# Tensor-engine split products: order of the three partial matmuls and separate waits for high and low halves in all projections

A Trainium2 kernel in raw Bass, reviewed for correctness before it was run.

## The reference

~~~python
import jax, jax.numpy as jnp
from jax import lax
import numpy as np
D_MODEL = 1024
BATCH = 1
SEQ = 512
DEPTH = 2
CHUNK = 64
CONV_W = 4
BR_W = 512
N_BRANCH = 3
DN_HEADS = 4
DN_DK = 128
DN_DV = 128
LRU_W = BR_W
LRU_BLOCKS = 8
LRU_BLK = LRU_W // LRU_BLOCKS
LRU_C = 8.0
LA_HEADS = 8
LA_HD = 64
LA_PAST = 8
LA_BAND = (LA_PAST + 1) * CHUNK
REL_CLIP = 128
MEM_LEN = 256
XA_HEADS = 4
XA_HD = D_MODEL // XA_HEADS
D_FF = 2816
ALPHA = (2 * DEPTH) ** 0.25
BETA = (8 * DEPTH) ** -0.25
LN_EPS = 1e-5
NORM_EPS = 1e-6
NEG_INF = -1e30
SPLITS = (DN_HEADS * DN_DK, DN_HEADS * DN_DK, DN_HEADS * DN_DV, DN_HEADS * DN_DV,
          DN_HEADS, DN_HEADS, LRU_W, LRU_W, LA_HEADS * LA_HD, LA_HEADS * LA_HD,
          LA_HEADS * LA_HD, N_BRANCH * D_MODEL)
N_IN = sum(SPLITS)
kernel_name = "hybrid_deltanet_rglru_chunkattn_deepnorm"
def layer_norm(x, g, b):
    xf = x.astype(jnp.float32)
    mu = xf.mean(-1, keepdims=True)
    var = jnp.square(xf - mu).mean(-1, keepdims=True)
    return ((xf - mu) * lax.rsqrt(var + LN_EPS) * g.astype(jnp.float32)
            + b.astype(jnp.float32)).astype(x.dtype)
def swiglu(x, w12, w3):
    g, u = jnp.split(x @ w12, 2, axis=-1)
    return (jax.nn.silu(g) * u) @ w3
def causal_dwconv(x, w):
    c = x.shape[-1]
    return lax.conv_general_dilated(
        x, w[:, None, :].astype(x.dtype), window_strides=(1,),
        padding=[(CONV_W - 1, 0)], dimension_numbers=('NWC', 'WIO', 'NWC'),
        feature_group_count=c)
def l2norm(t):
    return t * lax.rsqrt(jnp.sum(t * t, axis=-1, keepdims=True) + NORM_EPS)
def chunk_gated_delta(q, k, v, g, beta):
    b_, s_, h, dk = q.shape
    dv = v.shape[-1]
    n = s_ // CHUNK
    def chunks(t):
        t = t.reshape((b_, n, CHUNK, h) + t.shape[3:])
        return jnp.moveaxis(t, (1, 3), (0, 2))
    qc, kc, vc = chunks(q), chunks(k), chunks(v)
    G = jnp.cumsum(chunks(g), axis=-1)
    bc = chunks(beta)
    idx = jnp.arange(CHUNK)
    causal = idx[:, None] >= idx[None, :]
    decay = jnp.exp(jnp.where(causal, G[..., :, None] - G[..., None, :], -jnp.inf))
    kb = kc * bc[..., None]
    m = jnp.einsum('nbhid,nbhjd->nbhij', kb, kc) * decay
    m = jnp.where(idx[:, None] > idx[None, :], m, 0.0) + jnp.eye(CHUNK, dtype=m.dtype)
    rhs = jnp.concatenate([vc * bc[..., None], kb * jnp.exp(G)[..., None]], axis=-1)
    sol = lax.linalg.triangular_solve(m, rhs, left_side=True, lower=True,
                                      unit_diagonal=True)
    u, w = sol[..., :dv], sol[..., dv:]
    qk = jnp.einsum('nbhid,nbhjd->nbhij', qc, kc) * decay
    q_dec = qc * jnp.exp(G)[..., None]
    k_dec = kc * jnp.exp(G[..., -1:] - G)[..., None]
    g_last = jnp.exp(G[..., -1])
    def step(state, inp):
        qd, kd, u_i, w_i, qk_i, gl = inp
        v_new = u_i - jnp.einsum('bhck,bhkv->bhcv', w_i, state)
        o = (jnp.einsum('bhck,bhkv->bhcv', qd, state)
             + jnp.einsum('bhij,bhjv->bhiv', qk_i, v_new))
        state = state * gl[..., None, None] + jnp.einsum('bhck,bhcv->bhkv', kd, v_new)
        return state, o
    state0 = jnp.zeros((b_, h, dk, dv), jnp.float32)
    _, o = lax.scan(step, state0, (q_dec, k_dec, u, w, qk, g_last))
    return jnp.moveaxis(o, (0, 2), (1, 3)).reshape(b_, s_, h, dv)
def gated_deltanet(q, k, v, z, b, a, conv_w, a_log, dt_bias, norm_w):
    f32 = jnp.float32
    b_, s_ = q.shape[:2]
    qkv = jax.nn.silu(causal_dwconv(jnp.concatenate([q, k, v], axis=-1), conv_w))
    q, k, v = jnp.split(qkv.astype(f32), [DN_HEADS * DN_DK, 2 * DN_HEADS * DN_DK], axis=-1)
    q = l2norm(q.reshape(b_, s_, DN_HEADS, DN_DK)) * (DN_DK ** -0.5)
    k = l2norm(k.reshape(b_, s_, DN_HEADS, DN_DK))
    v = v.reshape(b_, s_, DN_HEADS, DN_DV)
    beta = jax.nn.sigmoid(b.astype(f32))
    g = -jnp.exp(a_log.astype(f32)) * jax.nn.softplus(a.astype(f32) + dt_bias.astype(f32))
    o = chunk_gated_delta(q, k, v, g, beta)
    zf = z.reshape(b_, s_, DN_HEADS, DN_DV).astype(f32)
    o = (o * lax.rsqrt(jnp.mean(o * o, axis=-1, keepdims=True) + NORM_EPS)
         * norm_w.astype(f32) * jax.nn.silu(zf))
    return o.reshape(b_, s_, DN_HEADS * DN_DV).astype(z.dtype)
def _lin_combine(e1, e2):
    a1, b1 = e1
    a2, b2 = e2
    return a1 * a2, a2 * b1 + b2
def rglru_branch(xb, gate_in, conv_w, conv_b, gate_w, gate_b, lam):
    f32 = jnp.float32
    b_, s_ = xb.shape[:2]
    xc = (causal_dwconv(xb, conv_w) + conv_b).astype(f32)
    blk = xc.reshape(b_, s_, LRU_BLOCKS, LRU_BLK)
    gates = jnp.einsum('bsnd,gnde->gbsne', blk, gate_w.astype(f32))
    gates = gates.reshape(2, b_, s_, LRU_W) + gate_b.astype(f32)[:, None, None, :]
    r = jax.nn.sigmoid(gates[0])
    i = jax.nn.sigmoid(gates[1])
    log_a = -LRU_C * r * jax.nn.softplus(-lam.astype(f32))
    a = jnp.exp(log_a)
    u = xc * i * jnp.sqrt(-jnp.expm1(2.0 * log_a))
    _, h = lax.associative_scan(_lin_combine, (a, u), axis=1)
    return (h * jax.nn.gelu(gate_in.astype(f32))).astype(xb.dtype)
def chunk_band_attention(q, k, v, rel_table):
    b_, s_ = q.shape[:2]
    n = s_ // CHUNK
    shp = (b_, n, CHUNK, LA_HEADS, LA_HD)
    q, k, v = q.reshape(shp), k.reshape(shp), v.reshape(shp)
    pad = ((0, 0), (LA_PAST, 0), (0, 0), (0, 0), (0, 0))
    kp, vp = jnp.pad(k, pad), jnp.pad(v, pad)
    kb = jnp.concatenate([kp[:, w:w + n] for w in range(LA_PAST + 1)], axis=2)
    vb = jnp.concatenate([vp[:, w:w + n] for w in range(LA_PAST + 1)], axis=2)
    s = jnp.einsum('bnqhd,bnkhd->bhnqk', q, kb,
                   preferred_element_type=jnp.float32) * (LA_HD ** -0.5)
    qi = jnp.arange(CHUNK)[:, None]
    kj = jnp.arange(LA_BAND)[None, :]
    rel = kj - LA_PAST * CHUNK - qi
    bias = rel_table.astype(jnp.float32)[:, jnp.clip(rel, -REL_CLIP, REL_CLIP) + REL_CLIP]
    valid = (jnp.arange(n)[:, None] - LA_PAST + kj // CHUNK) >= 0
    s = jnp.where(valid[None, None, :, None, :], s + bias[None, :, None], NEG_INF)
    p = jax.nn.softmax(s, axis=-1).astype(v.dtype)
    o = jnp.einsum('bhnqk,bnkhd->bnqhd', p, vb)
    return o.reshape(b_, s_, LA_HEADS * LA_HD)
def hybrid_mixer(x, w_in, dn_conv_w, dn_a_log, dn_dt_bias, dn_norm_w, lru_conv_w,
                 lru_conv_b, lru_gate_w, lru_gate_b, lru_lambda, la_rel_bias,
                 w_branch, w_out):
    b_, s_ = x.shape[:2]
    proj = x @ w_in
    (dq, dk, dv, dz, db, da, lx, lg, aq, ak, av, gl) = jnp.split(
        proj, np.cumsum(SPLITS)[:-1].tolist(), axis=-1)
    ya = gated_deltanet(dq, dk, dv, dz, db, da, dn_conv_w, dn_a_log, dn_dt_bias, dn_norm_w)
    yb = rglru_branch(lx, lg, lru_conv_w, lru_conv_b, lru_gate_w, lru_gate_b, lru_lambda)
    yc = chunk_band_attention(aq, ak, av, la_rel_bias)
    up = jnp.einsum('bsrc,rcd->bsrd', jnp.stack([ya, yb, yc], axis=2), w_branch)
    gates = jax.nn.sigmoid(gl.astype(jnp.float32)).reshape(b_, s_, N_BRANCH, D_MODEL)
    merged = jnp.sum(gates.astype(x.dtype) * up, axis=2)
    return merged @ w_out
def memory_cross_attention(x, mem, wq, wkv, wo):
    b_, s_ = x.shape[:2]
    q = (x @ wq).reshape(b_, s_, XA_HEADS, XA_HD)
    k, v = jnp.split(mem @ wkv, 2, axis=-1)
    k = k.reshape(b_, MEM_LEN, XA_HEADS, XA_HD)
    v = v.reshape(b_, MEM_LEN, XA_HEADS, XA_HD)
    s = jnp.einsum('bshd,bmhd->bhsm', q, k,
                   preferred_element_type=jnp.float32) * (XA_HD ** -0.5)
    p = jax.nn.softmax(s, axis=-1).astype(v.dtype)
    o = jnp.einsum('bhsm,bmhd->bshd', p, v).reshape(b_, s_, D_MODEL)
    return o @ wo
def setup_inputs(seed: int = 0) -> dict:
    key = jax.random.key(seed)
    ks = jax.random.split(key, 24)
    f32 = jnp.float32
    def nrm(k, shape, fan_in, scale=1.0):
        return jax.random.normal(k, shape, f32) * (scale * fan_in ** -0.5)
    x = jax.random.normal(ks[0], (BATCH, SEQ, D_MODEL), f32)
    mem = jax.random.normal(ks[1], (BATCH, MEM_LEN, D_MODEL), f32)
    ln_g = 1.0 + 0.02 * jax.random.normal(ks[2], (DEPTH, 4, D_MODEL), f32)
    ln_b = 0.02 * jax.random.normal(ks[3], (DEPTH, 4, D_MODEL), f32)
    ffn_w12 = nrm(ks[4], (DEPTH, 2, D_MODEL, 2 * D_FF), D_MODEL)
    ffn_w3 = nrm(ks[5], (DEPTH, 2, D_FF, D_MODEL), D_FF, BETA)
    mix_w_in = nrm(ks[6], (DEPTH, D_MODEL, N_IN), D_MODEL)
    dn_conv_w = nrm(ks[7], (DEPTH, CONV_W, 2 * DN_HEADS * DN_DK + DN_HEADS * DN_DV), CONV_W)
    dn_a_log = jnp.log(jax.random.uniform(ks[8], (DEPTH, DN_HEADS), f32, 1.0, 16.0))
    dt = jnp.exp(jax.random.uniform(ks[9], (DEPTH, DN_HEADS), f32,
                                    float(np.log(1e-3)), float(np.log(1e-1))))
    dn_dt_bias = dt + jnp.log(-jnp.expm1(-dt))
    dn_norm_w = 1.0 + 0.02 * jax.random.normal(ks[10], (DEPTH, DN_DV), f32)
    lru_conv_w = nrm(ks[11], (DEPTH, CONV_W, LRU_W), CONV_W)
    lru_conv_b = 0.01 * jax.random.normal(ks[12], (DEPTH, LRU_W), f32)
    lru_gate_w = nrm(ks[13], (DEPTH, 2, LRU_BLOCKS, LRU_BLK, LRU_BLK), LRU_BLK)
    lru_gate_b = 0.01 * jax.random.normal(ks[14], (DEPTH, 2, LRU_W), f32)
    a_c = jax.random.uniform(ks[15], (DEPTH, LRU_W), f32, 0.9, 0.999)
    a0 = a_c ** (1.0 / LRU_C)
    lru_lambda = jnp.log(a0) - jnp.log1p(-a0)
    la_rel_bias = 0.1 * jax.random.normal(ks[16], (DEPTH, LA_HEADS, 2 * REL_CLIP + 1), f32)
    w_branch = nrm(ks[17], (DEPTH, N_BRANCH, BR_W, D_MODEL), BR_W)
    mix_w_out = nrm(ks[18], (DEPTH, D_MODEL, D_MODEL), D_MODEL, BETA)
    xa_wq = nrm(ks[19], (DEPTH, D_MODEL, D_MODEL), D_MODEL)
    xa_wkv = nrm(ks[20], (DEPTH, D_MODEL, 2 * D_MODEL), D_MODEL)
    xa_wo = nrm(ks[21], (DEPTH, D_MODEL, D_MODEL), D_MODEL, BETA)
    return {"x": x, "mem": mem, "ln_g": ln_g, "ln_b": ln_b, "ffn_w12": ffn_w12,
            "ffn_w3": ffn_w3, "mix_w_in": mix_w_in, "dn_conv_w": dn_conv_w,
            "dn_a_log": dn_a_log, "dn_dt_bias": dn_dt_bias, "dn_norm_w": dn_norm_w,
            "lru_conv_w": lru_conv_w, "lru_conv_b": lru_conv_b, "lru_gate_w": lru_gate_w,
            "lru_gate_b": lru_gate_b, "lru_lambda": lru_lambda, "la_rel_bias": la_rel_bias,
            "w_branch": w_branch, "mix_w_out": mix_w_out, "xa_wq": xa_wq,
            "xa_wkv": xa_wkv, "xa_wo": xa_wo}
def reference(x, mem, ln_g, ln_b, ffn_w12, ffn_w3, mix_w_in, dn_conv_w, dn_a_log,
              dn_dt_bias, dn_norm_w, lru_conv_w, lru_conv_b, lru_gate_w, lru_gate_b,
              lru_lambda, la_rel_bias, w_branch, mix_w_out, xa_wq, xa_wkv, xa_wo):
    for l in range(DEPTH):
        x = layer_norm(ALPHA * x + 0.5 * swiglu(x, ffn_w12[l, 0], ffn_w3[l, 0]),
                       ln_g[l, 0], ln_b[l, 0])
        y = hybrid_mixer(x, mix_w_in[l], dn_conv_w[l], dn_a_log[l], dn_dt_bias[l],
                         dn_norm_w[l], lru_conv_w[l], lru_conv_b[l], lru_gate_w[l],
                         lru_gate_b[l], lru_lambda[l], la_rel_bias[l], w_branch[l],
                         mix_w_out[l])
        x = layer_norm(ALPHA * x + y, ln_g[l, 1], ln_b[l, 1])
        x = layer_norm(ALPHA * x + memory_cross_attention(x, mem, xa_wq[l], xa_wkv[l], xa_wo[l]),
                       ln_g[l, 2], ln_b[l, 2])
        x = layer_norm(ALPHA * x + 0.5 * swiglu(x, ffn_w12[l, 1], ffn_w3[l, 1]),
                       ln_g[l, 3], ln_b[l, 3])
    return x
_drawn_inputs = setup_inputs
def setup_inputs(seed=0):
    import zlib
    import numpy as np
    out = dict(_drawn_inputs(seed))
    spreads = {}
    factors = {'dn_norm_w': 8.0, 'lru_conv_b': 7.068, 'lru_gate_b': 64.0, 'la_rel_bias': 8.0}
    for name, (base, spread) in spreads.items():
        noise = np.random.default_rng([zlib.crc32(name.encode()), seed]).standard_normal(out[name].shape)
        drawn = base * np.exp(spread * noise) if base else spread * noise
        out[name] = __import__('jax').numpy.asarray(drawn.astype(out[name].dtype))
    for name, factor in factors.items():
        out[name] = (out[name] * factor).astype(out[name].dtype)
    return out
~~~

## The kernel before

This version passed the check below.

Parts that the change does not touch are left out, as marked.

~~~python
from contextlib import ExitStack, contextmanager
import numpy as np
import concourse.bass as bass
from concourse import mybir
F32 = mybir.dt.float32
F32R = mybir.dt.float32r
ALU = mybir.AluOpType
ACT = mybir.ActivationFunctionType
AX = mybir.AxisListType
P = 128
DEPTH = 2
SEQ = 512
DM = 1024
KD = DM // P
FF = 2816
KF = FF // P
BRW = 512
KB = BRW // P
NBR = 3
HA = 8
HDA = 64
HX = 4
MEM = 256
KM = MEM // P
HN = 4
CH = SEQ // P
REL = 128
ALPHA = (2 * DEPTH) ** 0.25
LN_EPS = 1e-5
NORM_EPS = 1e-6
NEG = -1e30
LRU_C = 8.0
LAYER_LINKS = 197
UNIT = 1024
SLOTS = 4
LEVELS = 7
PHASES = [("ffn_up0", 2 * KF, 2 * KF), ("ffn_down0", KD, 3 * KD), ("att_qk", 2 * KB, 2 * KB),
# ... lines 38 to 44 left out
TILES, UNITS = _t, _u
# ... lines 46 to 80 left out
MIXER = mixer_tiles()
MIXER_A = [sum(k[0] != "up" for k in MIXER[:t + 1]) for t in range(len(MIXER))]
MIXER_D = [sum(k[0] == "up" for k in MIXER[:t + 1]) for t in range(len(MIXER))]
INDEX = {k[:3]: t for t, k in enumerate(MIXER)}
PART = 2
FILL_LRU = 12
FILL_AHEAD = {(0, "norm_cols"): 10, (0, "k_spread"): 4, (0, "q_spread"): 2, (0, "kk"): 2, (0, "k_turned"): 2,
              (HN - 1, "rms_cols"): 2, (HN - 1, "o_spread"): 2}
FILL = {"v_turned": 1, "kq": 1, "inv0_turned": 1, "w": 1}
# ... lines 90 to 92 left out
PARTS = [(KB if k[0] == "up" else KD) // PART for k in MIXER]
PARTS_TO = [sum(PARTS[:t + 1]) for t in range(len(MIXER))]
FILL_END = PARTS_TO[INDEX["gate", 0, 1]]
# ... lines 96 to 100 left out
OWNER = {"ffn_up0": "d", "ffn_down0": "d", "att_qk": "a", "att_v": "a", "lru_x": "a", "lru_g": "a", "mixer": "both",
         "mix_out": "d", "mem_k": "a", "x_qa": "a", "mem_v": "a", "x_qb": "a", "x_out": "d",
         "ffn_up1": "d", "ffn_down1": "d"}
FREE_D, FREE_A = {}, {}
# ... lines 105 to 109 left out
FREED_D, FREED_A = _d, _a
P_LNG, P_LNB = 0, 4 * KD
P_CW = P_LNB + 4 * KD
P_LCW = P_CW + HN * 12
P_LCB = P_LCW + KB * 4
P_GB = P_LCB + KB
P_LAM = P_GB + 2 * KB
P_NW = P_LAM + KB
P_ALOG = P_NW + 1
P_DT = P_ALOG + 1
PAR = P_DT + 1
X_PARTS = 4
X_VALUES = {0: (0, 1, 2), 1: (3, 4, 5), 2: (6, 7)}
X_QUERIES = {3: [(0, 0), (0, 1), (0, 2)], 4: [(0, 3), (1, 0), (1, 1)], 5: [(1, 2), (1, 3)],
             6: [(2, 0), (2, 1)], 7: [(2, 2), (2, 3)], 8: [(3, 0), (3, 1)], 9: [(3, 2), (3, 3)]}
X_VALUES_OUT = 2
X_QUERY_OUT = {4: 0, 5: 1, 7: 2, 9: 3}
X_OUT_AHEAD = {11: [(0, 0)], 12: [(1, 0)], 13: [(0, 1)], 14: [(1, 1)], 15: [(0, 2), (1, 2)]}
X_AHEAD = 2
C_ID, C_CAUSAL, C_FLIP, C_LEVEL = 0, P, 2 * P, 3 * P
CONST = (3 + LEVELS) * P
# ... lines 131 to 201 left out
DN_PE = delta_steps(lambda n: only(n, "kk", "k_turned"), pe_beside, pe_core, pe_tail, lambda p: only(p, "rms_cols", "o_spread"))
DN_ACT = delta_steps(lambda n: only(n, "kg"), act_beside, act_core, act_tail, lambda p: [(HN, "std")] + only(p, "z_th", "y_hi"))
DN_DVE = delta_steps(lambda n: only(n, "m", "c0", "kd"), dve_beside, dve_core, dve_tail,
                     lambda p: [(HN, "rate")] + only(p, "z_gate", "o_normed", "y", "y_lo"))
CORE = {x for h in range(HN) for x in pe_core(h, lambda s: []) + pe_tail(h, [])}
LRU_BESIDE_DVE = ({4 * p + 5 + n: ("conv", p, n) for p in range(KB) for n in range(4)}
                  | {4 * p + 21 + n: ("g_arg", p, n) for p in range(KB) for n in range(2)}
                  | {4 * p + 24: ("g_gate", p, 0) for p in range(KB)})
LRU_BESIDE_ACT = {4 * p + 4: ("x", p) for p in range(KB)} | {4 * p + 20: ("g_sq", p) for p in range(KB)} | {
    4 * p + 23: ("g_th", p) for p in range(KB)}
LRU_BESIDE_END = 4 * (KB - 1) + 25
LRU_ACT = [(f"{x}{p}",) for p in range(KB) for x in ("g_sq", "g_th")]
LRU_ACT += [(f"{x}{p}",) for p in range(KB) for x in ("r", "i", "a", "s")]
LRU_ACT += [(f"q{p}",) for p in range(KB)] + [(f"y_hi{p}",) for p in range(KB)]
LRU_DVE = [(f"conv{p}",) for p in range(KB)] + [(f"{x}{p}",) for p in range(KB) for x in ("g_arg", "g_gate")]
LRU_DVE += [(f"{x}{p}",) for p in range(KB) for x in ("q", "xi")]
LRU_DVE += [(x,) for p in range(KB) for x in ([f"h{p}", f"y{p}"] + ([f"y_lo{p - 1}"] if p else []))] + [(f"y_lo{KB - 1}",)]
def trunk(nc, xT, memT, stream, par_d, ba_w_d, gate_w_d, table_d, const_d, ext_d, outT):
    with ExitStack() as ctx:
        def sem(name):
            return ctx.enter_context(nc.semaphore(name))
        def sb(name, shape, dt=F32, scope=ctx):
            return scope.enter_context(nc.sbuf_tensor(name, shape, dt))
# ... lines 225 to 244 left out
        with ExitStack() as ffn:
            hh = sb("hh", [P, KF, SEQ], F32R, ffn)
            hl = sb("hl", [P, KF, SEQ], F32R, ffn)
        with ExitStack() as mix:
            ych = sb("ych", [P, 2 * KB, SEQ], F32R, mix)
# ... lines 250 to 318 left out
        unit_loaded = [sem(f"unit_loaded{s}") for s in range(SLOTS)]
        hi_step, unit_split, unit_begun = sem("hi_step"), sem("unit_split"), sem("unit_begun")
        consts_set, waited_apart = sem("consts_set"), sem("waited_apart")
        acc_ready = Signal(sem("acc_ready"), TILES)
        freed_d = Signal(sem("freed_d"), FREED_D, start=4)
        freed_a = Signal(sem("freed_a"), FREED_A, start=4)
        silu_th = Signal(sem("silu_th"), 2 * KF)
        inner_hi = Signal(sem("inner_hi"), 2 * KF)
        inner_lo = Signal(sem("inner_lo"), 2 * KF)
        y_sq = Signal(sem("y_sq"), 4 * KD)
        y_added, sq_added = (Signal(sem(n), 4 * n_) for n, n_ in (("y_added", KD - 1), ("sq_added", KD - 2)))
# ... lines 330 to 332 left out
        centred, affine = Signal(sem("centred"), 4 * KD), Signal(sem("affine"), 4 * KD)
        x_hi, x_lo = Signal(sem("x_hi"), 4 * KD, KD), Signal(sem("x_lo"), 4 * KD, KD)
        ext_padded = Signal(sem("ext_padded"), 1)
        bias_flipped, bias_copied = Signal(sem("bias_flipped"), 4), Signal(sem("bias_copied"), 4)
# ... lines 337 to 350 left out
        partial = Signal(sem("partial"), KD)
        merged, merged_hi, merged_lo = (Signal(sem(n), KD) for n in ("merged", "merged_hi", "merged_lo"))
        mem_hi, mem_lo = Signal(sem("mem_hi"), 1), Signal(sem("mem_lo"), 1)
        x_scores, x_row_max, x_exps, x_probs, x_turned, x_turned_out = (
            Signal(sem(n), HX * CH) for n in ("x_scores", "x_row_max", "x_exps", "x_probs", "x_turned", "x_turned_out"))
        x_att_out = Signal(sem("x_att_out"), 2 * HX, start=1)
        xo_hi, xo_lo = (Signal(sem(n), 2 * HX) for n in ("xo_hi", "xo_lo"))
        dve_step, act_step = sem("dve_step"), sem("act_step")
        acc = ctx.enter_context(nc.psum_tensor("acc", [P, 4, SEQ], F32))
        aux = ctx.enter_context(nc.psum_tensor("aux", [P, 4, SEQ], F32))
# ... lines 361 to 369 left out
        ROUNDS = DEPTH * UNITS // SLOTS
        block = ctx.enter_context(nc.Block())
        @block.sync
        def _(sp):
# ... lines 374 to 376 left out
            with sp.Fori(1, ROUNDS) as i:
                for s in range(SLOTS):
                    sp.wait_ge(unit_split, i * SLOTS + (s - SLOTS + 1))
                    sp.dma_start(raw[:, s, :], stream[i * SLOTS + s]).then_inc(unit_loaded[s], 16)
            sp.wait_ge(x_hi.sem, x_hi.start + DEPTH * x_hi.per_layer)
            sp.dma_start(outT.rearrange("(k p) t -> p k t", p=P), xf[:, :, :]).then_inc(out_stored, 16)
            sp.wait_ge(out_stored, 16)
        @block.gpsimd
        def _(pool):
            pool.dma_start(const[:, :], const_d).then_inc(const_loaded, 16)
            pool.memset(ones[:, :], 1.0).then_inc(consts_set, 1)
            pool.memset(mean_w[:, :], 1.0 / DM).then_inc(consts_set, 1)
            pool.memset(eps_rms[:, :], NORM_EPS).then_inc(consts_set, 1)
            pool.memset(eps_l2[:, :], 4 * NORM_EPS).then_inc(consts_set, 1)
            pool.memset(eps_0[:, :], 0.0).then_inc(consts_set, 1)
            pool.memset(rms_w[:, :], 4.0 / P).then_inc(consts_set, 1)
            def split(i, s):
                pool.tensor_scalar(wh[:, s, :], raw[:, s, :], 1.0, 0.0, ALU.mult, ALU.add).then_inc(hi_step, 1)
                pool.wait_ge(hi_step, i * SLOTS + (s + 1))
                pool.tensor_tensor(wl[:, s, :], raw[:, s, :], wh[:, s, :].bitcast(F32), ALU.subtract).then_inc(unit_split, 1)
            for s in range(SLOTS):
                pool.wait_ge(unit_loaded[s], 16)
                split(0, s)
            with pool.Fori(1, ROUNDS) as i:
                for s in range(SLOTS):
                    pool.wait_ge(unit_loaded[s], i * 16 + 16)
                    wait_apart(pool, unit_begun, i * SLOTS + (s - SLOTS + 2))
                    split(i, s)
        @block.tensor
        def _(pe):
            def mm(out, w, x, start=True, stop=True):
                return pe.matmul(out, w, x, start=start, stop=stop, skip_group_check=True)
            def three(out, w_hi, w_lo, x_hi_, x_lo_, start, stop, begins=False):
                first = mm(out, w_hi, x_hi_, start, False)
                if begins:
                    first.then_inc(unit_begun, 1)
                mm(out, w_hi, x_lo_, False, False)
                return mm(out, w_lo, x_hi_, False, stop)
            def unit_here(layer, u):
                pe.wait_ge(unit_split, layer * UNITS + (u + 1))
            def unit(out, s, k_tiles, at, rhs, start, stop, ready=None, begins=True):
                for n, k in enumerate(k_tiles):
                    if ready is not None:
                        ready(k)
                    c = slice((at + n) * P, (at + n + 1) * P)
                    last = three(out, wh[:, s, c], wl[:, s, c], *rhs(k), start and n == 0,
                                 stop and n == len(k_tiles) - 1, begins=begins and n == 0)
                return last
            def of_x(k):
                return xh[:, k, :], xl[:, k, :]
            def x_ready(l, norm):
                return lambda k: pe.wait_ge(x_lo.sem, x_lo.at(l, (norm - 1) * KD + k + 1))
            def free_bank(l, name, t):
                sig, base = (freed_d, FREE_D[name]) if OWNER[name] == "d" else (freed_a, FREE_A[name])
                pe.wait_ge(sig.sem, sig.at(l, base) + t)
            def simple_tile(l, name, n, ready=None, cols=slice(0, SEQ), rhs=of_x, i=0):
                free_bank(l, name, i * 4 + (n - 3))
                unit_here(l, i * 4 + (UNIT0[name] + n))
                unit(acc[:, n % 4, cols], n % SLOTS, range(KD), 0, rhs, True, True, ready).then_inc(acc_ready.sem, 1)
            def first_four(l, name, norm):
                free_bank(l, name, 0)
                ready = x_ready(l, norm)
                for k in range(KD):
                    ready(k)
                    for n in range(4):
                        if k == 0:
                            unit_here(l, UNIT0[name] + n)
                        c = slice(k * P, (k + 1) * P)
                        last = three(acc[:, n, :], wh[:, n, c], wl[:, n, c], *of_x(k), k == 0, k == KD - 1,
                                     begins=k == (KD - 1 if n else 0))
                        if k == KD - 1:
                            last.then_inc(acc_ready.sem, 1)
            def out_projection(l, name, norm, tile, beside=None):
                with pe.Fori(0, KD // 4) as i:
                    for n in range(4):
                        free_bank(l, name, i * 4 + (n - 3))
                        tile(i, n).then_inc(acc_ready.sem, 1)
                norm_sums(l, norm, beside)
            def norm_sums(l, norm, beside=None):
                pe.wait_ge(sq_added.sem, sq_added.at(l, (norm + 1) * (KD - 2)))
                for c in range(CH):
                    mm(aux[:, c, 0:1], sq_sum[:, c * P:(c + 1) * P], mean_w[:, 0:1], True, False)
                pe.wait_ge(y_added.sem, y_added.at(l, (norm + 1) * (KD - 1)))
                for c in range(CH):
                    last = mm(acc[:, 3, c:c + 1], y_sum[:, c * P:(c + 1) * P], mean_w[:, 0:1])
                last.then_inc(means_ready.sem, 1)
                pe.wait_ge(y_sq.sem, y_sq.at(l, (norm + 1) * KD))
                for c in range(CH):
                    last = mm(aux[:, c, 0:1], tmp[3][:, c * P:(c + 1) * P], mean_w[:, 0:1], False, True)
                last.then_inc(sums_ready.sem, 1)
                if beside is not None:
                    beside(l)
                for n in range(2):
                    pe.wait_ge(rate_ready.sem, rate_ready.at(l, 2 * norm + n + 1))
                    for c in range(CH):
                        last = mm(aux[:, 2 + n, c * P:(c + 1) * P], stat[:, 3 + n, c:c + 1].broadcast_to([P, P]), ident)
                    last.then_inc(rate_spread.sem, 1)
            def one_unit(l, name, rhs, ready):
                def tile(i, n):
                    unit_here(l, i * 4 + (UNIT0[name] + n))
                    return unit(acc[:, n, :], n, range(KD), 0, rhs, True, True, ready if n == 0 else None)
                return tile
            def ffn(l, which, norm):
                up, down = f"ffn_up{which}", f"ffn_down{which}"
                first_four(l, up, norm)
                with pe.Fori(1, KF // 2) as i:
                    for n in range(4):
                        simple_tile(l, up, n, i=i)
                def inner_ready(k):
                    pe.wait_ge(inner_lo.sem, inner_lo.at(l, which * KF + k + 1))
                def tile(i, n):
                    parts = [range(0, 8), range(8, 16), range(16, KF)]
                    for m, ks in enumerate(parts):
                        unit_here(l, i * 12 + (UNIT0[down] + 3 * n + m))
                        last = unit(acc[:, n, :], (3 * n + m) % SLOTS, ks, 0, lambda k: (hh[:, k, :], hl[:, k, :]),
                                    m == 0, m == 2, inner_ready if n == 0 else None)
                    return last
                out_projection(l, down, norm, tile)
            def attention(l):
                first_four(l, "att_qk", 1)
                ba_product(l)
                for n in range(KB, 2 * KB):
                    simple_tile(l, "att_qk", n)
                for t in range(CH):
                    free_bank(l, "att_v", t - 3)
                for n in range(4):
                    unit_here(l, UNIT0["att_v"] + n)
                    for t in range(CH):
                        for m in range(2):
                            k, c = 2 * n + m, slice(m * BRW, (m + 1) * BRW)
                            tok = slice(t * P, (t + 1) * P)
                            o = acc[:, t, :]
                            first = mm(o, xh[:, k, tok], wh[:, n, c], k == 0, False)
                            if t == 0 and m == 0:
                                first.then_inc(unit_begun, 1)
                            mm(o, xh[:, k, tok], wl[:, n, c], False, False)
                            last = mm(o, xl[:, k, tok], wh[:, n, c], False, k == KD - 1)
                        if n == 3:
                            last.then_inc(acc_ready.sem, 1)
# ... lines 516 to 525 left out
                def score(n):
                    h, i = divmod(n, CH)
                    rows_ = slice(HDA * (h % 2), HDA * (h % 2) + HDA)
                    if n >= 2:
                        pe.wait_ge(biased.sem, biased.at(l, n - 1))
# ... lines 531 to 540 left out
                def values(h):
                    bank = acc[HDA * (h % 2):HDA * (h % 2) + HDA, (h // 2) % 2, :]
                    pe.wait_ge(turned_out.sem, turned_out.at(l, CH * (h + 1)))
                    if h % 2 == 0 and h >= 4:
                        pe.wait_ge(yc_lo.sem, yc_lo.at(l, h // 2 - 1))
                    for j in range(CH):
# ... lines 547 to 549 left out
                def lru_part(n):
# ... lines 551 to 556 left out
                    k = part * (KD // CH)
                    last = unit(o, j % SLOTS, range(k, k + KD // CH), k, of_x, part == 0, part == CH - 1,
                                begins=part == 0)
                    if part == CH - 1:
                        last.then_inc(acc_ready.sem, 1)
# ... lines 562 to 583 left out
            def ba_product(l):
# ... lines 585 to 587 left out
                last.then_inc(ba_ready.sem, 1)
            mixer = [(t, part) for t in range(len(MIXER)) for part in range(PARTS[t])]
            mixer_at = [0]
            def fill(l, parts, branch_a=False):
                for _ in range(parts):
                    if mixer_at[0] == len(mixer):
                        return
                    t, part = mixer[mixer_at[0]]
                    kind, a, b, u, at = MIXER[t]
                    if (kind, a) == ("up", 0) and not branch_a:
                        return
                    mixer_at[0] += 1
# ... lines 600 to 612 left out
                    k = (KB * a if kind == "up" else 0) + part * PART
                    last = unit(o, u % SLOTS, range(k, k + PART), at, of_y if kind == "up" else of_x, part == 0,
                                part == PARTS[t] - 1, begins=at == 0)
                    if part == PARTS[t] - 1:
                        last.then_inc(acc_ready.sem, 1)
            def delta(l):
# ... lines 619 to 637 left out
                def beside(s, n, p):
                    if s == 1 and n < HN:
                        if n:
                            dve(n - 1, "qk")
# ... lines 642 to 656 left out
                    if s == 5 and n < HN:
                        dve(n - 1, "rate")
                        spread(n, 0, "k_spread")
                    if s == 6 and n < HN:
                        if p >= 0:
                            dve(p, "o_normed")
# ... lines 663 to 665 left out
                def keys_by_keys(n):
# ... lines 667 to 670 left out
                    for c in range(CH):
                        tok = slice(c * P, (c + 1) * P)
                        last = mm(tiles(B4)[:, c, :], k[:, tok], k[:, tok])
                    done(last, n, "kk")
# ... lines 675 to 684 left out
                for h in range(HN):
# ... lines 686 to 697 left out
                    for c in range(CH):
                        tok = slice(c * P, (c + 1) * P)
                        last = mm(tiles(B5)[:, c, :], dc[:, 1, tok], dc[:, 0, tok])
                    done(last, h, "kq")
# ... lines 702 to 708 left out
                    for s in range(1, LEVELS):
                        if s == LEVELS - 1 and h:
                            if h + 1 < HN:
                                dve(h + 1, "k_normed")
# ... lines 713 to 745 left out
                    for c in range(CH):
# ... lines 747 to 753 left out
                        if c:
                            last = mm(o, tiles(tmp[2])[:, c, :], state[:, :], False, True)
                        done(last, h, f"v{c}")
                        filled(h, f"o{c}")
                        if c == 0 and h + 1 < HN:
                            dve(h + 1, "q_normed")
                        elif c == 0 and h:
                            dve(h - 1, "o_normed")
                        dve(h, f"v{c}")
                        o = tiles(B5)[:, c, :]
                        if c:
                            mm(o, state[:, :], dc[:, 0, c * P:(c + 1) * P], True, False)
                        done(mm(o, vn[:, :], qk[:, c, :], c == 0, True), h, f"o{c}")
                        if c < CH - 1:
                            done(mm(B7[:, 0:P], kd[:, c, :], vn[:, :]), h, f"s{c}")
                        if c == 1 and h + 1 < HN:
                            keys_turned(h + 1)
            def delta_end(l):
# ... lines 772 to 781 left out
            def merge(l):
                delta_end(l)
                fill(l, len(mixer))
                wait_apart(pe, dn_dve.sem, dn_dve.after(l, HN - 1, "y_lo"))
                fill(l, len(mixer), branch_a=True)
                assert mixer_at[0] == len(mixer)
            def of_y(k):
                if k < KB:
                    return yah[:, k, :], yal[:, k, :]
                return ych[:, k - KB, :], ycl[:, k - KB, :]
            def memory_keys(l, tiles_=slice(1, KD)):
                if tiles_.start == 0:
                    pe.wait_ge(freed_d.sem, freed_d.at(l, FREE_D["mix_out"] + KD))
                    pe.wait_ge(mem_lo.sem, mem_lo.at(l, 1))
                for n in range(tiles_.start, tiles_.stop):
                    simple_tile(l, "mem_k", n, cols=slice(0, MEM), rhs=lambda k: (meh[:, k, :], mel[:, k, :]))
            def memory_values(l, k):
                if k == 0:
# ... lines 800 to 802 left out
                for t in range(4):
                    tok = slice((t // 2) * P, (t // 2 + 1) * P)
                    c = slice((t % 2) * SEQ, (t % 2 + 1) * SEQ)
                    s = k % SLOTS
                    first = mm(acc[:, t, :], meh[:, k, tok], wh[:, s, c], k == 0, False)
                    if t == 0:
                        first.then_inc(unit_begun, 1)
                    mm(acc[:, t, :], meh[:, k, tok], wl[:, s, c], False, False)
                    last = mm(acc[:, t, :], mel[:, k, tok], wh[:, s, c], False, k == KD - 1)
                    if k == KD - 1:
                        last.then_inc(acc_ready.sem, 1)
            def query_part(l, n, part):
                if part == 0:
                    before = FREE_A["mem_v"] + n + 1 if n < 2 else FREE_A["x_qb"] + n - 1
                    pe.wait_ge(freed_a.sem, freed_a.at(l, before))
                    unit_here(l, UNIT0["x_qb"] + n)
                k = part * (KD // X_PARTS)
                last = unit(acc[:, n % 2, :], n % SLOTS, range(k, k + KD // X_PARTS), k, of_x, part == 0,
                            part == X_PARTS - 1, begins=part == 0)
                if part == X_PARTS - 1:
                    last.then_inc(acc_ready.sem, 1)
            def of_o(k):
                return oh[:, k, :], ol[:, k, :]
            def o_ready(l):
                return lambda k: pe.wait_ge(xo_lo.sem, xo_lo.at(l, k + 1))
            def out_ahead(l, n, head):
                if head == 0:
                    pe.wait_ge(freed_a.sem, freed_a.at(l, FREE_A["x_qb"] + 2 + n + 1))
                    unit_here(l, UNIT0["x_out"] + n)
                unit(acc[:, n, :], n % SLOTS, range(2 * head, 2 * head + 2), 2 * head, of_o, head == 0, False,
                     o_ready(l), begins=n == 0 and head == 0)
            def cross_attention(l):
                first_four(l, "x_qa", 2)
                def score(n):
                    h, i = divmod(n, CH)
                    if i == 0:
                        queries = FREE_A["x_qa"] + 2 * h + 2 if h < 2 else FREE_A["x_qb"] + 2 * h - 2
                        pe.wait_ge(freed_a.sem, freed_a.at(l, queries))
                    if n >= 2:
                        pe.wait_ge(x_exps.sem, x_exps.at(l, n - 1))
                    for m in range(2):
                        last = mm(aux[:, n % 2, 0:MEM], xq[:, 2 * h + m, i * P:(i + 1) * P], xk[:, 2 * h + m, :], m == 0, m == 1)
                    last.then_inc(x_scores.sem, 1)
                def turn(n):
                    pe.wait_ge(x_probs.sem, x_probs.at(l, n + 1))
                    if n >= 2:
                        pe.wait_ge(x_turned_out.sem, x_turned_out.at(l, n - 1))
                    for j in range(KM):
                        last = pe.transpose(aux[:, 2 + n % 2, j * P:(j + 1) * P], x_sc(n)[:, j * P:(j + 1) * P], ident)
                    last.then_inc(x_turned.sem, 1)
                def values(h):
# ... lines 854 to 856 left out
                    for m in range(2):
                        if h:
                            pe.wait_ge(xo_lo.sem, xo_lo.at(l, 2 * h + m - 1))
                        for j in range(KM):
                            f = slice((2 * h + m) * P, (2 * h + m + 1) * P)
                            last = mm(acc[:, 2 + m, :], xv[:, j, f], tmp[2 + j][:, :], j == 0, j == KM - 1)
                        last.then_inc(x_att_out.sem, 1)
# ... lines 864 to 877 left out
            def x_out_projection(l):
                done = 2 * (HX - 1)
                for n in range(KD):
                    if n < X_AHEAD:
                        last = unit(acc[:, n, :], n, range(done, KD), done, of_o, False, True, o_ready(l), begins=n > 0)
                    else:
                        free_bank(l, "x_out", n - 3)
                        unit_here(l, UNIT0["x_out"] + n)
                        last = unit(acc[:, n % 4, :], n % SLOTS, range(KD), 0, of_o, True, True)
                    last.then_inc(acc_ready.sem, 1)
                norm_sums(l, 2)
            pe.sem_inc(att_out.sem, 1)
            pe.sem_inc(x_att_out.sem, 1)
            pe.wait_ge(consts_set, 6)
            pe.wait_ge(const_loaded, 16)
            with pe.Fori(0, DEPTH) as l:
                ffn(l, 0, 0)
                attention(l)
                rg_lru(l)
                delta(l)
                merge(l)
                wait_apart(pe, freed_a.sem, freed_a.at(l, FREE_A["mixer"] + MIXER_A[-1]))
                out_projection(l, "mix_out", 1, one_unit(
                    l, "mix_out", lambda k: (mh[:, k, :], ml[:, k, :]),
                    lambda k: pe.wait_ge(merged_lo.sem, merged_lo.at(l, k + 1))), lambda l: memory_keys(l, slice(0, 1)))
                memory_keys(l)
                cross_attention(l)
                x_out_projection(l)
                ffn(l, 1, 3)
        HALF_STEP = 0.5 * 0.5 / ALPHA
        GATE_STEP = 0.5 / ALPHA
        GELU_IN = float(np.sqrt(2.0 / np.pi))
        @block.scalar
        def _(act):
            chain = Chain(act, act_step)
            def fn(out, in_, func, **kw):
                return act.activation(out, in_, func, **kw)
            def tile_ready(l, name, n):
                act.wait_ge(acc_ready.sem, acc_ready.at(l, TILE0[name] + 1) + n)
            def ffn_inner(l, which):
                up = f"ffn_up{which}"
                with act.Fori(0, KF // 2) as i:
                    for m in range(2):
                        tile_ready(l, up, i * 4 + 2 * m)
                        act.wait_ge(freed_d.sem, freed_d.at(l, FREE_D[up] + 2 * m) + i * 4)
                        fn(tmp[0][:, :], acc[:, 2 * m, :], ACT.Tanh, scale=0.5).then_inc(silu_th.sem, 1)
                        act.wait_ge(freed_d.sem, freed_d.at(l, FREE_D[up] + 2 * m + 2) + i * 4)
                        fn(hh[:, i * 2 + m, :], tmp[2][:, :], ACT.Copy).then_inc(inner_hi.sem, 1)
            def out_projection(l, name, norm):
                for d in range(KD):
# ... lines 928 to 932 left out
            def layer_norm(l, norm, beside=None, loads=None):
                act.wait_ge(variance.sem, variance.at(l, norm + 1))
                fn(stat[:, 2, :], stat[:, 2, :], ACT.Sqrt, bias=eps_0[:, :]).then_inc(deviation.sem, 1)
                if loads is not None:
                    loads(l)
                act.wait_ge(par_loaded, l * 16 + 16)
                for d in range(KD):
# ... lines 940 to 943 left out
                    act.wait_ge(affine.sem, affine.at(l, norm * KD + d + 1))
                    fn(xh[:, d, :], xf[:, d, :], ACT.Copy).then_inc(x_hi.sem, 1)
                    if beside is not None:
                        beside(l, d)
            def attention(l):
# ... lines 949 to 970 left out
                for n in range(HA * CH):
# ... lines 972 to 975 left out
                    if n >= 1:
                        turned_copy(n - 1)
                    if n >= 2 and (n - 1) % (2 * CH) == 0:
                        out_copy((n - 1) // (2 * CH) - 1)
                    lru_beside(l, n)
# ... lines 981 to 1027 left out
            def mixer_tile(l, t):
                kind, a, b = MIXER[t][:3]
                tile_ready(l, "mixer", t)
                if kind == "proj":
                    if a and b < 3:
                        act.wait_ge(dn_dve.sem, dn_dve.after(l, a - 1, f"conv{b}"))
                    elif a >= 2:
# ... lines 1035 to 1037 left out
                slot = a - 1 if a else b % 2
                if a == 2 or (a == 0 and b == 1):
                    if b or a == 0:
                        act.wait_ge(partial.sem, partial.at(l, b if a else KD))
                elif a == 0 and b >= 2:
                    act.wait_ge(merged.sem, merged.at(l, b - 1))
                elif a == 0 or b:
# ... lines 1045 to 1047 left out
            def drain(l, count):
                while drained[0] < len(MIXER) and PARTS_TO[drained[0]] <= count:
                    if MIXER[drained[0]][0] != "up":
                        mixer_tile(l, drained[0])
# ... lines 1052 to 1132 left out
            def merge(l):
                def split(d):
                    act.wait_ge(merged.sem, merged.at(l, d + 1))
                    fn(mh[:, d, :], xf[:, d, :], ACT.Copy).then_inc(merged_hi.sem, 1)
                for d in range(0, KD, 2):
                    drain(l, PARTS_TO[INDEX["gate", 0, d + 1]])
# ... lines 1139 to 1152 left out
            def cross_attention(l):
# ... lines 1154 to 1165 left out
                def out_copy(h):
                    for m in range(2):
                        act.wait_ge(x_att_out.sem, x_att_out.at(l, 2 * h + m + 1))
                        fn(oh[:, 2 * h + m, :], acc[:, 2 + m, :], ACT.Copy).then_inc(xo_hi.sem, 1)
                for n in range(HX * CH):
                    act.wait_ge(x_row_max.sem, x_row_max.at(l, n + 1))
# ... lines 1172 to 1193 left out
            for k in range(KD):
                fn(xh[:, k, :], xf[:, k, :], ACT.Copy).then_inc(x_hi.sem, 1)
            with act.Fori(0, DEPTH) as l:
                act.wait_ge(x_hi.sem, x_hi.at(l, 0))
                act.dma_start(par[:, :], par_d[l]).then_inc(par_loaded, 16)
                ffn_inner(l, 0)
# ... lines 1200 to 1221 left out
        def _(dve):
# ... lines 1223 to 1227 left out
            def low(dst, whole, high):
                return tt_(dst, whole, high.bitcast(F32), ALU.subtract)
            def ffn_inner(l, which):
                up = f"ffn_up{which}"
                with dve.Fori(0, KF // 2) as i:
                    for m in range(2):
                        j = i * 2 + m
                        dve.wait_ge(silu_th.sem, silu_th.at(l, which * KF + 1) + j)
                        stt_(tmp[1][:, :], tmp[0][:, :], 1.0, acc[:, 2 * m, :], ALU.add, ALU.mult).then_inc(freed_d.sem, 1)
                        dve.wait_ge(freed_d.sem, freed_d.at(l, FREE_D[up] + 2 * m + 1) + i * 4)
                        tile_ready(l, up, i * 4 + (2 * m + 1))
                        tt_(tmp[2][:, :], tmp[1][:, :], acc[:, 2 * m + 1, :], ALU.mult).then_inc(freed_d.sem, 1)
                        dve.wait_ge(inner_hi.sem, inner_hi.at(l, which * KF + 1) + j)
                        low(hl[:, j, :], tmp[2][:, :], hh[:, j, :]).then_inc(inner_lo.sem, 1)
            def out_projection(l, name, norm, factor, parts=False):
                for d in range(KD):
                    if parts:
                        tt_(xf[:, d, :], xh[:, d, :].bitcast(F32), xl[:, d, :].bitcast(F32), ALU.add).then_inc(x_whole.sem, 1)
                        dve.wait_ge(x_whole.sem, x_whole.at(l, 1) + d)
                    tile_ready(l, name, d)
# ... lines 1248 to 1260 left out
            def layer_norm(l, norm):
# ... lines 1262 to 1271 left out
                def split(d):
                    dve.wait_ge(x_hi.sem, x_hi.at(l, norm * KD + d + 1))
                    low(xl[:, d, :], xf[:, d, :], xh[:, d, :]).then_inc(x_lo.sem, 1)
                dve.wait_ge(rate_spread.sem, rate_spread.at(l, 2 * norm + 1))
                for d in range(KD):
# ... lines 1277 to 1573 left out
            def merge(l):
                def low_part(d):
                    dve.wait_ge(merged_hi.sem, merged_hi.at(l, d + 1))
                    low(ml[:, d, :], xf[:, d, :], mh[:, d, :]).then_inc(merged_lo.sem, 1)
                for d in range(0, KD, 2):
                    drain(l, PARTS_TO[INDEX["up", 0, d + 1]])
# ... lines 1580 to 1583 left out
                low_part(KD - 1)
                dve.wait_ge(merged_lo.sem, merged_lo.at(l, KD))
            def cross_attention(l):
                def normalise(n):
# ... lines 1588 to 1590 left out
                def out_low(h):
                    for m in range(2):
                        dve.wait_ge(xo_hi.sem, xo_hi.at(l, 2 * h + m + 1))
                        low(ol[:, 2 * h + m, :], acc[:, 2 + m, :], oh[:, 2 * h + m, :]).then_inc(xo_lo.sem, 1)
                for n in range(HX * CH):
                    dve.wait_ge(x_scores.sem, x_scores.at(l, n + 1))
# ... lines 1597 to 1606 left out
            for k in range(KD):
                dve.wait_ge(x_hi.sem, k + 1)
                low(xl[:, k, :], xf[:, k, :], xh[:, k, :]).then_inc(x_lo.sem, 1)
            with chain.loop(DEPTH, LAYER_LINKS) as l:
                ffn_inner(l, 0)
# ... lines 1612 to 1628 left out
def pack(x, mem, ln_g, ln_b, ffn_w12, ffn_w3, mix_w_in, dn_conv_w, dn_a_log, dn_dt_bias, dn_norm_w, lru_conv_w,
         lru_conv_b, lru_gate_w, lru_gate_b, lru_lambda, la_rel_bias, w_branch, mix_w_out, xa_wq, xa_wkv, xa_wo):
    A = np.asarray
# ... lines 1632 to 1701 left out
def kernel(**inputs):
# ... lines 1703 to 1706 left out
    ins = {n: nc.dram_tensor(n, a.shape, mybir.dt.from_np(a.dtype), kind="ExternalInput").ap() for n, a in arrays.items()}
    ext_d = nc.dram_tensor("rel_scratch", (HA, 3 * P - 1), F32).ap()
    out = nc.dram_tensor("out_xT", (DM, SEQ), F32, kind="ExternalOutput").ap()
# ... lines 1710 to 1714 left out
~~~

## The change

Each fp32-like product is built from three float32r matmuls: high by high, low weight by high activation, and high weight by low activation. Only the last one needs the low half of the activation, so it moves to the end and gets its own wait. The tensor engine can then start as soon as the scalar engine has written the high half, while the vector engine is still subtracting to form the low half. In `first_four` the eight high-half matmuls of four banks run ahead of the four low-half ones for each k, so more work hides the latency.

~~~diff
--- before.py
+++ after.py
@@ -405,28 +405,32 @@
         @block.tensor
         def _(pe):
             def mm(out, w, x, start=True, stop=True):
                 return pe.matmul(out, w, x, start=start, stop=stop, skip_group_check=True)
-            def three(out, w_hi, w_lo, x_hi_, x_lo_, start, stop, begins=False):
+            def three(out, w_hi, w_lo, x_hi_, x_lo_, start, stop, begins=False, low_ready=None):
                 first = mm(out, w_hi, x_hi_, start, False)
                 if begins:
                     first.then_inc(unit_begun, 1)
-                mm(out, w_hi, x_lo_, False, False)
-                return mm(out, w_lo, x_hi_, False, stop)
+                mm(out, w_lo, x_hi_, False, False)
+                if low_ready is not None:
+                    low_ready()
+                return mm(out, w_hi, x_lo_, False, stop)
             def unit_here(layer, u):
                 pe.wait_ge(unit_split, layer * UNITS + (u + 1))
             def unit(out, s, k_tiles, at, rhs, start, stop, ready=None, begins=True):
                 for n, k in enumerate(k_tiles):
-                    if ready is not None:
-                        ready(k)
+                    low_ready = None if ready is None else ready(k)
                     c = slice((at + n) * P, (at + n + 1) * P)
                     last = three(out, wh[:, s, c], wl[:, s, c], *rhs(k), start and n == 0,
-                                 stop and n == len(k_tiles) - 1, begins=begins and n == 0)
+                                 stop and n == len(k_tiles) - 1, begins=begins and n == 0, low_ready=low_ready)
                 return last
             def of_x(k):
                 return xh[:, k, :], xl[:, k, :]
-            def x_ready(l, norm):
-                return lambda k: pe.wait_ge(x_lo.sem, x_lo.at(l, (norm - 1) * KD + k + 1))
+            def halves_ready(l, hi, lo, at):
+                def ready(k):
+                    pe.wait_ge(hi.sem, hi.at(l, at + k + 1))
+                    return lambda: pe.wait_ge(lo.sem, lo.at(l, at + k + 1))
+                return ready
             def free_bank(l, name, t):
                 sig, base = (freed_d, FREE_D[name]) if OWNER[name] == "d" else (freed_a, FREE_A[name])
                 pe.wait_ge(sig.sem, sig.at(l, base) + t)
             def simple_tile(l, name, n, ready=None, cols=slice(0, SEQ), rhs=of_x, i=0):
@@ -434,17 +438,22 @@
                 unit_here(l, i * 4 + (UNIT0[name] + n))
                 unit(acc[:, n % 4, cols], n % SLOTS, range(KD), 0, rhs, True, True, ready).then_inc(acc_ready.sem, 1)
             def first_four(l, name, norm):
                 free_bank(l, name, 0)
-                ready = x_ready(l, norm)
+                ready = halves_ready(l, x_hi, x_lo, (norm - 1) * KD)
                 for k in range(KD):
-                    ready(k)
+                    low_ready = ready(k)
+                    c = slice(k * P, (k + 1) * P)
                     for n in range(4):
                         if k == 0:
                             unit_here(l, UNIT0[name] + n)
-                        c = slice(k * P, (k + 1) * P)
-                        last = three(acc[:, n, :], wh[:, n, c], wl[:, n, c], *of_x(k), k == 0, k == KD - 1,
-                                     begins=k == (KD - 1 if n else 0))
+                        first = mm(acc[:, n, :], wh[:, n, c], xh[:, k, :], k == 0, False)
+                        if k == (KD - 1 if n else 0):
+                            first.then_inc(unit_begun, 1)
+                        mm(acc[:, n, :], wl[:, n, c], xh[:, k, :], False, False)
+                    low_ready()
+                    for n in range(4):
+                        last = mm(acc[:, n, :], wh[:, n, c], xl[:, k, :], False, k == KD - 1)
                         if k == KD - 1:
                             last.then_inc(acc_ready.sem, 1)
             def out_projection(l, name, norm, tile, beside=None):
                 with pe.Fori(0, KD // 4) as i:
@@ -481,10 +490,9 @@
                 first_four(l, up, norm)
                 with pe.Fori(1, KF // 2) as i:
                     for n in range(4):
                         simple_tile(l, up, n, i=i)
-                def inner_ready(k):
-                    pe.wait_ge(inner_lo.sem, inner_lo.at(l, which * KF + k + 1))
+                inner_ready = halves_ready(l, inner_hi, inner_lo, which * KF)
                 def tile(i, n):
                     parts = [range(0, 8), range(8, 16), range(16, KF)]
                     for m, ks in enumerate(parts):
                         unit_here(l, i * 12 + (UNIT0[down] + 3 * n + m))
@@ -823,9 +831,9 @@
                     last.then_inc(acc_ready.sem, 1)
             def of_o(k):
                 return oh[:, k, :], ol[:, k, :]
             def o_ready(l):
-                return lambda k: pe.wait_ge(xo_lo.sem, xo_lo.at(l, k + 1))
+                return halves_ready(l, xo_hi, xo_lo, 0)
             def out_ahead(l, n, head):
                 if head == 0:
                     pe.wait_ge(freed_a.sem, freed_a.at(l, FREE_A["x_qb"] + 2 + n + 1))
                     unit_here(l, UNIT0["x_out"] + n)
@@ -898,9 +906,9 @@
                 merge(l)
                 wait_apart(pe, freed_a.sem, freed_a.at(l, FREE_A["mixer"] + MIXER_A[-1]))
                 out_projection(l, "mix_out", 1, one_unit(
                     l, "mix_out", lambda k: (mh[:, k, :], ml[:, k, :]),
-                    lambda k: pe.wait_ge(merged_lo.sem, merged_lo.at(l, k + 1))), lambda l: memory_keys(l, slice(0, 1)))
+                    halves_ready(l, merged_hi, merged_lo, 0)), lambda l: memory_keys(l, slice(0, 1)))
                 memory_keys(l)
                 cross_attention(l)
                 x_out_projection(l)
                 ffn(l, 1, 3)
~~~

## The check

The check is the build for the chip, then a run in the instruction-level simulator with its race detector on. The run must end, and the outputs must be finite and agree with the reference within bounds. The ways it can end:

A. it passes
B. a data race: two accesses to the same memory (SBUF, PSUM or DRAM) that nothing orders, a PSUM bank conflict among them
C. a semaphore race: a wait that different increments can meet, or an increment or clear that is not ordered with a wait and can change what the wait sees
D. deadlock or hang: instructions wait on each other for ever, whether the build finds the cycle, the simulator stops, or the run times out
E. NaN or inf turns up in an output or on the way
F. wrong values: finite, but they differ from the reference by more than the check allows
G. a read of memory that was never written or still holds another tile's data, or an access out of bounds
H. the build refuses the kernel: no space, an operand or instruction that the hardware rules do not allow, or a check of the builder such as low-precision accumulation
I. the chip stops the program with an error

## The review, before the run

**Readiness waits.** `halves_ready` waits on `hi.at(l, at + k + 1)` and returns the wait on `lo`.
- For `first_four` the offset is `(norm - 1) * KD`. With norm 0 and layer 0, `x_hi` and `x_lo` both start at KD, so k = 0 waits for 1 and k = 7 for 8. This matches the KD increments each signal gets before the loop.
- `inner_hi`, `xo_hi` and `merged_hi` are each incremented once per tile by the scalar engine, as their low partners are by the vector engine. The old offsets carry over.
- Each low wait only moves later on the tensor engine, and each high wait was already implied by the old low wait, so there is no new cycle.

**Activation buffers.** `xh`, `hh`, `oh` and `mh` are read after their high signal. On the tensor engine, `xl`, `hl`, `ol` and `ml` are read only in the third matmul, after `low_ready()`. In `three`, waits sit between matmuls of one group, which does no harm to accumulation.

**PSUM.**
- `start` is still on the first matmul of each bank.
- `stop` and `acc_ready` are still on the last matmul of each bank.
- In `first_four` each n has its own bank, so interleaving cannot clear another group's bits.
- Starting on `x_hi` instead of `x_lo` is still after the means in `acc[:, 3, ...]` were consumed, since `x_hi` follows `affine`.
- In `out_ahead` the tensor engine writes banks 0 and 1 while `out_low` reads banks 2 and 3.

**Weight slots.** This is the place that deserves the least trust. `wh` and `wl` have four slots, rewritten by gpsimd in `split`. Its only guard against the tensor engine is `wait_apart(pool, unit_begun, i * SLOTS + (s - SLOTS + 2))`. For i = 1 this asks for 2, 3, 4 and 5 at s = 0, 1, 2 and 3. The meaning is that unit u may be overwritten once unit u + 1 has begun, which holds only if every matmul of u precedes the first counted matmul of u + 1.

`unit` keeps that property, since all three products of a unit are issued before the next unit is counted as begun. The old `first_four` kept it too. At k = KD − 1 it issued all three matmuls for n = 0, and only then the first of n = 1, which carried the increment.

The new `first_four` breaks it. At k = 7 the first loop issues, in order:
- n = 0: `wh[0]`·`xh`, `wl[0]`·`xh`
- n = 1: `wh[1]`·`xh`, which brings `unit_begun` to 2
- n = 2: its first matmul brings it to 3
- n = 3: its first matmul brings it to 4

Only after that, and after `low_ready()`, does the second loop run `mm(acc[:, n, :], wh[:, n, c], xl[:, k, :], False, k == KD - 1)`. This reads columns 896–1023 of `wh` slots 0 to 3.

Gpsimd is released for slot 0 at count 2, with the n = 0 low-half matmul still five matmuls and one semaphore wait away. Slots 1 and 2 are released at counts 3 and 4, also before their last reads. Slot 3 needs count 5, given by the next unit, and stays safe. `wl` is safe because its last use comes before the next n's increment.

No other edge closes this. `unit_loaded` comes from the DMA, which waits only on `unit_split`, gpsimd's own signal. `x_lo` orders the vector engine, not gpsimd. The write `pool.tensor_scalar(wh[:, s, :], ...)` covers the whole slot, including the columns still to be read.

The exposure is not marginal. A unit costs the tensor engine 24 matmuls of 512 columns, so the next raw units are probably loaded and gpsimd parked on this very wait. It recurs in `ffn_up0`, `att_qk`, `x_qa` and `ffn_up1` of both layers. Left undetected, it would mix the next unit's weights into the k = 7 term and give wrong values. The race detector should report the unordered read and write first.

**Build.** Operand shapes and dtypes are unchanged. `x_ready` is gone, and every use shown has been replaced.

Chances: A 4%, B 89%, C 1%, D 1%, E 0%, F 4%, G 0%, H 1%, I 0%.

Forecast: B.

## The result

The version failed with a data race.

~~~text
RaceCondition: Single-core race (core 0)
WRITE(wh) without proper synchronization with prior op READ(wh) which is PE instruction #93, but this WRITE is only synchronized with PE instructions through #87.
Prior Instruction I-335 :  PE Matmult wait:S[x_lo]>=R[PE_tmp_323] out=[dt.float32@acc_set:[[2048, 128], [1, 512]]] in=[dt.float32r@xl_set+3584:[[4096, 128], [1, 512]], dt.float32r@wh_set+896:[[4096, 128], [1, 128]]] start_tensor_calc=False stop_tensor_calc=True tile_size=(128, 128) tile_position=(0, 0)  update:S[acc_ready]++1
Current Instruction I-146 :  PL TensorScalarPtr out=[dt.float32r@wh_set:[[4096, 128], [1, 1024]]] in=[dt.float32@raw_set:[[4096, 128], [1, 1024]], 1, 0] op0=AluOpType.mult reverse0=False op1=AluOpType.add reverse1=False apply_transpose=False is_tensor_scalar_addr=False is_scalar_tensor_tensor=False is_tensor_tensor_scan=False negate_second_output=False  update:S[hi_step]++1
~~~

## The repair

A later version passed the same check. Against the failing version:

~~~diff
--- before.py
+++ after.py
@@ -434,33 +434,35 @@
                 sig, base = (freed_d, FREE_D[name]) if OWNER[name] == "d" else (freed_a, FREE_A[name])
                 pe.wait_ge(sig.sem, sig.at(l, base) + t)
             def simple_tile(l, name, n, ready=None, cols=slice(0, SEQ), rhs=of_x, i=0):
                 free_bank(l, name, i * 4 + (n - 3))
                 unit_here(l, i * 4 + (UNIT0[name] + n))
                 unit(acc[:, n % 4, cols], n % SLOTS, range(KD), 0, rhs, True, True, ready).then_inc(acc_ready.sem, 1)
             def first_four(l, name, norm):
                 free_bank(l, name, 0)
                 ready = halves_ready(l, x_hi, x_lo, (norm - 1) * KD)
-                for k in range(KD):
+                together = KD - 2
+                for k in range(together):
                     low_ready = ready(k)
                     c = slice(k * P, (k + 1) * P)
                     for n in range(4):
                         if k == 0:
                             unit_here(l, UNIT0[name] + n)
                         first = mm(acc[:, n, :], wh[:, n, c], xh[:, k, :], k == 0, False)
-                        if k == (KD - 1 if n else 0):
+                        if k == 0 and n == 0:
                             first.then_inc(unit_begun, 1)
                         mm(acc[:, n, :], wl[:, n, c], xh[:, k, :], False, False)
                     low_ready()
                     for n in range(4):
-                        last = mm(acc[:, n, :], wh[:, n, c], xl[:, k, :], False, k == KD - 1)
-                        if k == KD - 1:
-                            last.then_inc(acc_ready.sem, 1)
+                        mm(acc[:, n, :], wh[:, n, c], xl[:, k, :], False, False)
+                for n in range(4):
+                    unit(acc[:, n, :], n, range(together, KD), together, of_x, False, True,
+                         ready if n == 0 else None, begins=n > 0).then_inc(acc_ready.sem, 1)
             def out_projection(l, name, norm, tile, beside=None):
                 with pe.Fori(0, KD // 4) as i:
                     for n in range(4):
                         free_bank(l, name, i * 4 + (n - 3))
                         tile(i, n).then_inc(acc_ready.sem, 1)
                 norm_sums(l, norm, beside)
             def norm_sums(l, norm, beside=None):
                 pe.wait_ge(sq_added.sem, sq_added.at(l, (norm + 1) * (KD - 2)))
                 for c in range(CH):
~~~

## Which parts matter

Each of these was run through the same check:

- only the part of the repair at lines 443 to 443 (from `for k in range(KD):`) of the failing version: deadlocked ("DeadlockException: Deadlock detected! / simulate(): machine quiescent with 6 timeline(s) still parked — deadlock: /   core 0 I-11591: parked on SemWait { wait: SyncWait { sync_type: semaphore, id: 115, ant_name: Some("unit_split"), wait_mode: sem_ge_reg, wait_value: None, wait_reg: Some("SP_tmp_64") }, receive_overhead_ns: 0 }")
- only the part of the repair at lines 450 to 450 (from `if k == (KD - 1 if n else 0):`) of the failing version: deadlocked ("DeadlockException: Deadlock detected! / simulate(): machine quiescent with 41 timeline(s) still parked — deadlock: /   core 0 I-11703: parked on SemWait { wait: SyncWait { sync_type: semaphore, id: 115, ant_name: Some("unit_split"), wait_mode: sem_ge_reg, wait_value: None, wait_reg: Some("SP_tmp_64") }, receive_overhead_ns: 0 }")
- the repair without its part at lines 450 to 450 (from `if k == (KD - 1 if n else 0):`) of the failing version: passed the check
- the repair without its part at lines 455 to 457 (from `last = mm(acc[:, n, :], wh[:, n, c], xl[:, k, :], False, k == KD - 1)`) of the failing version: deadlocked ("DeadlockException: Deadlock detected! / simulate(): machine quiescent with 6 timeline(s) still parked — deadlock: /   core 0 I-11591: parked on SemWait { wait: SyncWait { sync_type: semaphore, id: 115, ant_name: Some("unit_split"), wait_mode: sem_ge_reg, wait_value: None, wait_reg: Some("SP_tmp_64") }, receive_overhead_ns: 0 }")

## Why

**The fault.** The guard on the weight slots is `wait_apart(pool, unit_begun, i * SLOTS + (s - SLOTS + 2))`. For i = 1 and s = 0 it asks for 2. That count means that unit 1 has begun, and it is used as proof that unit 0 is finished. The proof holds only if the tensor engine issues every read of slot 0 before the matmul that makes the count 2.

The changed `first_four` keeps the increment at `if k == (KD - 1 if n else 0):` but moves the products with `xl` into a second loop over n. At k = 7 the tensor engine now issues:
- n = 0: `wh[0]`·`xh`, then `wl[0]`·`xh`;
- n = 1: `wh[1]`·`xh`, which raises `unit_begun` to 2;
- five more high-half matmuls, of which the first ones of n = 2 and n = 3 raise the count to 3 and 4;
- after `low_ready()`, `mm(acc[:, n, :], wh[:, n, c], xl[:, k, :], False, k == KD - 1)` for n = 0 to 3.

**The arithmetic of the message.** Each k issues 12 matmuls, so k = 0 to 6 gives 84. Counted from 1 over matmuls only, n = 1's first matmul at k = 7 is 87, and n = 0's low-half matmul is 84 + 8 + 1 = 93. The tool says the same: a read at #93, and a write ordered only "through #87". The operands agree. `xl_set+3584` is 7 × 512, and `wh_set+896` is slot 0, column 7 × 128. The write, `pool.tensor_scalar(wh[:, s, :], ...)`, covers all 1024 columns of slot 0.

By the same count slots 1 and 2 are released too early, at 3 and 4. The run stopped at slot 0, so no message shows those, nor the later calls of `first_four`.

**What repairs it.** Two parts work together.
- `for k in range(together):` ends the interleaving at k = 5.
- The final loop calls `unit(...)` for k = 6 and 7 bank by bank, with `begins=n > 0`.

All six matmuls of bank n then precede the first matmul of bank n + 1, which carries the increment. Every read of slot n once more comes before the count that releases it. The missing order is restored, so this is a cure.

**What the runs of parts show.** The change at line 450 is not needed, because the repair without it passed. With k at most 5, the old condition is true only for n = 0 at k = 0, exactly like the new one.

The shortened loop alone, or the repair without lines 455 to 457, deadlocks. `unit_begun` stays at 1, and k = 6 and 7 and the `acc_ready` increments are never issued. In gpsimd's code the wait for count 2 stands before the fifth split. In the tensor engine's code the next increment stands in `simple_tile` after `unit_here`, which needs that fifth split. In these two runs `free_bank`, which comes before `unit_here`, cannot pass either, because a tile of `ffn_up0` is freed only after the missing `acc_ready`. Neither can go first. The sync engine is parked behind them: four splits satisfy its waits for i = 1, and i = 2, s = 0 needs 5.

Line 450 alone deadlocks by the same cycle, although `acc_ready` is raised there, because three increments of `unit_begun` are lost.

**Not settled.** Grouping only the last k (`together = KD - 1`) should give the same order; not run. The split high and low waits remain elsewhere in the version that passed, so they are not the fault.

## On a chip

The hazard is real on a chip: the architecture page says the engines run independent streams ordered only by semaphores, and the code has no semaphore between the late read of `wh` and gpsimd's write. If gpsimd's write lands first, the k = 7 product with `xl` uses weights of the unit four later, the next one in that slot. How often that happens, and how large the error in this correction term would be, is not shown by any run.

## The review in hindsight

The review named the fault, the line and the letter. The deciding step was to write down what the release count promises, "unit u may be overwritten once unit u + 1 has begun", and then list the issue order at k = 7 against it. Its remark that the low-half matmul of n = 0 is "still five matmuls and one semaphore wait away" matches the tool's #87 and #93. It also looked for another ordering edge through `unit_loaded` and `x_lo` and found none.

One statement is right about the k = 7 term but goes further than the runs show. The review says an undetected race "would mix the next unit's weights into the k = 7 term and give wrong values". Within that term only the correction product with `xl` could take the wrong weights; the two products with `xh` are issued before the count that releases each slot. Whether that small term would exceed the bounds was not worked out, and no run shows it.

## What to carry to other kernels

When a buffer is released by a signal that the next work item has begun, that signal alone covers just the reads of the old item that are finished when it is raised. So check that all of them are issued before the instruction that raises it, and that the engine completes them in that order. After any reordering or loop split on the reader's side, list the issue order around each increment and look for reads of the old slot that now follow it. Keep the increments and the completion signals when moving the reads: here, dropping them without the matching loop turned the race into a deadlock.
